# A change to a kernel

A Trainium2 kernel in Tile for eight cores. Each change is traced through the code before it is run; then its result is given, and at the end why.

## The inputs

From the reference program:

~~~python
D_MODEL = 2048
BATCH = 1
SEQ = 256
DEPTH = 1
D_MIX = D_MODEL
D_ATTN = D_MIX // 2
D_SSM = D_MIX - D_ATTN
HEAD_DIM = 128
N_HEADS = D_ATTN // HEAD_DIM
N_KV = 2
HEADS_PER_KV = N_HEADS // N_KV
D_KV = N_KV * HEAD_DIM
CMP_LEN = 32
CMP_STRIDE = 16
CMP_HIDDEN = HEAD_DIM
SEL_BLOCK = 64
N_SELECT = 16
WINDOW = 512
WIN_Q_BLOCK = 128
SEL_Q_BLOCK = 32
N_BUCKETS = 32
MAX_DISTANCE = 128
SSM_GROUP = 16
SSM_GROUPS = D_SSM // SSM_GROUP
SSM_STATE = 64
D_FF = 5632
EPS = 1e-6
N_IN = D_ATTN + 6 * D_KV + 3 * N_HEADS + D_SSM
NEG = -1e30
kernel_name = "hymba_nsa_s5_macaron_block"
~~~

The reference program's inputs, by name, type and shape, before any split over the cores:

~~~text
x: bfloat16 [1, 256, 2048]
ffn1_norm: bfloat16 [1, 2048]
ffn1_w1: bfloat16 [1, 2048, 5632]
ffn1_w3: bfloat16 [1, 2048, 5632]
ffn1_w2: bfloat16 [1, 5632, 2048]
mix_norm: bfloat16 [1, 2048]
w_in: bfloat16 [1, 2048, 3608]
cmp_pe_k: bfloat16 [1, 32, 128]
cmp_w1_k: bfloat16 [1, 4096, 128]
cmp_b1_k: bfloat16 [1, 128]
cmp_w2_k: bfloat16 [1, 128, 128]
cmp_pe_v: bfloat16 [1, 32, 128]
cmp_w1_v: bfloat16 [1, 4096, 128]
cmp_b1_v: bfloat16 [1, 128]
cmp_w2_v: bfloat16 [1, 128, 128]
rel_bias: bfloat16 [32, 8]
ssm_lam_re: bfloat16 [1, 64, 64]
ssm_lam_im: bfloat16 [1, 64, 64]
ssm_log_step: bfloat16 [1, 64]
ssm_b_re: bfloat16 [1, 64, 64, 16]
ssm_b_im: bfloat16 [1, 64, 64, 16]
ssm_c_re: bfloat16 [1, 64, 16, 64]
ssm_c_im: bfloat16 [1, 64, 16, 64]
ssm_d: bfloat16 [1, 1024]
glu_w: bfloat16 [1, 1024, 1024]
glu_b: bfloat16 [1, 1024]
w_out: bfloat16 [1, 2048, 2048]
ffn2_norm: bfloat16 [1, 2048]
ffn2_w1: bfloat16 [1, 2048, 5632]
ffn2_w3: bfloat16 [1, 2048, 5632]
ffn2_w2: bfloat16 [1, 5632, 2048]
final_norm: bfloat16 [2048]
~~~

## The kernel

This version passes the check below. Parts that the changes do not touch are left out, as marked.

~~~python
import math
LOG = []
import ml_dtypes
import numpy as np
import concourse.bass as bass
from concourse import mybir
BF = mybir.dt.bfloat16
HF = mybir.dt.float16
F32 = mybir.dt.float32
ACT = mybir.ActivationFunctionType
ALU = mybir.AluOpType
AX = mybir.AxisListType
MESH = ("core_a", "core_b", "hbm")
NH = 2
T = 256 // NH
EPS = 1e-6
PS = 2.0 ** -6
NEG = -1e30
MAGIC = 12582912.0
GC = math.sqrt(2.0 / math.pi)
L = 8
DEPTH = 2
C = 32
Cn = C // NH
ORDER = ("D1B D2A finA D2B fssA fs2A *6 aA finB *20 nA n2A bA fssB fs2B e1A e5A e2A e6A bB aB sA c5A nB "
         "n2B s2A s3A peA c6A e2B e6B e1B e5B dA yA e3A gA g4A c5B gtB c6B y2A y4A kA gtA dB e3B *4 "
         "g2A qA k2A e4A gB g4B qB hA tA e4B t2A t3A sB h2A h4A kB *33 h3A s2B s3B pA p2A g2B tB "
         "oA k2B zA z2A z3A t2B t3B yB hB *6 wA pB y2B y4B w2A p2B w3A h2B h4B *23 w4A w5A *4 h3B "
         "zB oB TA *6 U0A wB z2B z3B NA N2A w2B w3B U1A E0A X0A w4B w5B U2A U1B NB N2B E1A X1A U0B "
         "E2A X2A U2B U3A E2B X2B U4A E3A X3A U5B E1B X1B F1A E4A X4A U5A F2A E5A X5A U4B U3B E0B X0B F3A "
         "F1B E5B X5B E4B X4B E3B X3B RA OA TB F2B F3B RB OB ")
def input_shard_spec():
    col3 = (None, None, MESH)
    return {
        "ffn1_w1": col3, "ffn1_w3": col3, "ffn1_w2": col3,
        "ffn2_w1": col3, "ffn2_w3": col3, "ffn2_w2": col3,
        "mix_norm": (None, MESH), "ffn2_norm": (None, MESH), "final_norm": (MESH,),
        "rel_bias": (None, MESH),
        "ssm_lam_re": (None, MESH, None), "ssm_lam_im": (None, MESH, None),
        "ssm_log_step": (None, MESH),
        "ssm_b_re": (None, MESH, None, None), "ssm_b_im": (None, MESH, None, None),
        "ssm_c_re": (None, MESH, None, None), "ssm_c_im": (None, MESH, None, None),
        "ssm_d": (None, MESH), "glu_w": col3, "glu_b": (None, MESH), "w_out": col3,
    }
def _buckets():
    d = np.arange(256)
    nf = np.maximum(d, 1).astype(np.float32)
    large = 16 + (np.log(nf / np.float32(16)) / np.float32(math.log(8.0)) * np.float32(16)).astype(np.int32)
    large = np.minimum(large, 31)
    return np.where(d < 16, d, large)
def _consts():
    idn = np.eye(128, dtype=np.float32)
    cst = np.zeros((128, 297), np.float32)
    cst[:, 0:128] = np.eye(128)[::-1]
    s = np.arange(128)
    cst[:, 128:256] = ((s[:, None] // 64) == ((s[None, :] % 32) // 16))
    cst[:, 256:265] = np.arange(9)[None]
    cst[:, 265:297] = 8.0 * np.arange(32)[None]
    oh = np.zeros((33, 512), np.float32)
    bk = _buckets()
    for k in range(512):
        dist = 255 - k
        oh[bk[dist] if dist >= 0 else 32, k] = 1.0
    b = ml_dtypes.bfloat16
    return idn.astype(b), cst.astype(b), oh.astype(b)
def kernel(tc, ins, outs):
    nc = tc.nc
    V, S, G, PE, Q = nc.vector, nc.scalar, nc.gpsimd, nc.tensor, nc.sync
    out = outs[0]
    id_np, cst_np, oh_np = _consts()
    id_d = nc.inline_tensor(id_np, "id_tab")
    cst_d = nc.inline_tensor(cst_np, "cst_tab")
    oh_d = nc.inline_tensor(oh_np, "oh_tab")
    pid = Q.partition_id()
    pG = pid // 4
    pj = pid % 4
    vG = V.partition_id() // 4
    P = tc.tile_pool
    with P(name="w", bufs=1) as wp, P(name="a", bufs=1) as ap, P(name="tmp", bufs=1) as tp, \
            P(name="psA", bufs=4, space=bass.MemoryType.PSUM) as psA, \
            P(name="psB", bufs=3, space=bass.MemoryType.PSUM) as psB, \
            P(name="psW", bufs=1, space=bass.MemoryType.PSUM) as psW, \
            P(name="dr", bufs=1, space=bass.MemoryType.DRAM) as dp:
        def pa(shape, dt=F32, tag="A"):
            pool = psA if tag == "A" else psB
            return pool.tile(shape, dt, tag=tag, name="ps" + tag)
        hr = range(NH)
        rs = [ap.tile([128, 8, 256], HF, name=f"rs{h}") for h in hr]
        hg = [ap.tile([128, 8, 256], HF, name=f"hg{h}") for h in hr]
        ss1 = [ap.tile([128, 8, 1], F32, name=f"ss1_{h}") for h in hr]
        ss2 = [ap.tile([128, 8, 1], F32, name=f"ss2_{h}") for h in hr]
        ss3 = [ap.tile([128, 8, 1], F32, name=f"ss3_{h}") for h in hr]
        nbs = [(0, 7), (7, 8)]
        cpall = [ap.tile([128, 8, 2 * nbs[h][1]], F32, name=f"cpall{h}") for h in hr]
        hall = [[ap.tile([128, 8, 2 * T], HF, name=f"hall{h}_{g}") for g in range(3)] for h in hr]
        def part(h, g, n, dt=None):
            v = hall[h][g][:].rearrange("p r t -> p (r t)")[:, n * 8 * T:(n + 1) * 8 * T]
            if dt is not None:
                v = v.bitcast(dt)
            return v.rearrange("p (r t) -> p r t", r=8)
        def piece(h, i, split=False):
            if split and i // 2 == 1:
                return part(h, 1, i % 2)
            return hall[h][i // 2][:, :, (i % 2) * T:(i % 2) * T + T]
        kvall = [part(h, 1, 0) for h in hr]
        aall = [part(h, 1, 1) for h in hr]
        yall = [part(h, 2, 0, BF) for h in hr]
        sall = [part(h, 2, 1, BF) for h in hr]
        shared = []
        for grp in (hg, hall[0], hall[1], ss1, ss2, ss3, cpall):
            shared += [t[:] for t in grp]
        with tc.collective(replica_groups=[list(range(8))], shared_outs=shared, sems=18 * NH) as cc, \
                tc.manual_schedule():
            semi = [0]
            def send(dst, src, **kw):
                s = cc.sems[semi[0]]
                semi[0] += 1
                inc = cc.remote_dma_broadcast_einops(dst, src, remote_sem=s, **kw)
                cc.wait_inc(s, inc, acquire=[dst])
            def bcast(dst, src):
                f = " ".join("abc"[:len(src.shape) - 1])
                send(dst, src, repeat=f"R p {f} -> S p R {f}")
            def a2a(dst, src):
                send(dst, src, rearrange="R p S f -> S p R f")
            dmas = []
            def ld(o, i, depth=0):
                d = Q.dma_start(out=o, in_=i)
                if depth < 0:
                    return
                if depth:
                    tc.add_manual_dep(d.ins, dmas[-depth].ins.name,
                                      mybir.DependencyInfo(mybir.DependencyClass.Sync, mybir.DependencyReason.DATA),
                                      reason="load queue depth")
                dmas.append(d)
            idb = ap.tile([128, 128], BF, name="idb")
            idf = ap.tile([128, 128], F32, name="idf")
            idh = ap.tile([128, 128], HF, name="idh")
            onesf = ap.tile([128, 128], F32, name="onesf")
            onesb = ap.tile([128, 1], BF, name="onesb")
            mhalf = ap.tile([128, 2], F32, name="mhalf")
            cst = ap.tile([128, 297], BF, name="cst")
            jb = cst[:, 0:128]
            xoT = ap.tile([128, 2, 256], F32, name="xoT")
            h1 = ap.tile([128, 2, 256], F32, name="h1")
            R1 = ap.tile([128, 256], F32, name="R1")
            hid1 = ap.tile([128, NH, 6, T], HF, name="hid1")
            wu = wp.tile([128, 16, 128], BF, name="wu")
            wkv = wp.tile([128, 16, 128], BF, name="wkv")
            wc = wp.tile([128, 16, 67], BF, name="wc")
            wq = wp.tile([128, 16, 128], BF, name="wq")
            ep_ctx = P(name="early", bufs=1)
            ep = ep_ctx.__enter__()
            xr = ep.tile([128, 2, 2048], BF, name="xr")
            g1r = ep.tile([16, 128], BF, name="g1r")
            b1b = ap.tile([128, 2], BF, name="b1b")
            cw2 = ap.tile([128, 2, 128], BF, name="cw2")
            gm = ap.tile([128, 2, 2], BF, name="gm")
            gfb = ap.tile([128, 256], BF, name="gfb")
            lam = ep.tile([128, 2, 4], BF, name="lam")
            lsb = ep.tile([128, 4], BF, name="lsb")
            bcz = ep.tile([128, 2, 4, 2, 16], BF, name="bcz")
            cl = ep.tile([128, 2, 2, 64], BF, name="cl")
            dcol = ap.tile([128, 2], BF, name="dcol")
            rb = ap.tile([33, 1], BF, name="rb")
            ohb = ep.tile([33, 512], BF, name="ohb")
            xo = ep.tile([128, 2, 256], BF, name="xo")
# ... lines 167 to 170 left out
            peT = ap.tile([64, 2, 32], BF, name="peT")
# ... lines 172 to 174 left out
            def w13_tiles(sfx):
                return (wp.tile([128, 16, 768], BF, name="w13a" + sfx, tag="w13a"),
                        wp.tile([128, 16, 640], BF, name="w13b" + sfx, tag="w13b"))
            def w13_loads(w, n1, n3):
                v1 = ins[n1][0].rearrange("(j p) c -> p j c", p=128)
                v3 = ins[n3][0].rearrange("(j p) c -> p j c", p=128)
                res = [[], []]
                for kc in range(4):
                    ks = slice(kc * 4, kc * 4 + 4)
                    res[0].append([(w[0][:, ks, 0:384], v1[:, ks, 0:384]), (w[0][:, ks, 384:768], v3[:, ks, 0:384])])
                    res[1].append([(w[1][:, ks, 0:320], v1[:, ks, 384:704]), (w[1][:, ks, 384:640], v3[:, ks, 384:640])])
                res[1][0].insert(0, (w[1][:, :, 320:384], v3[:, :, 640:704]))
                return res
            def wsl(w, k, i, b):
                if i < 3:
                    return w[0][:, k, b * 384 + i * 128:b * 384 + i * 128 + 128]
                if i < 5:
                    return w[1][:, k, b * 384 + (i - 3) * 128:b * 384 + (i - 3) * 128 + 128]
                return w[1][:, k, 256:384]
            def w2_tiles(sfx):
                return [wp.tile([128, 8, 256], BF, name=f"w2_{i}{sfx}", tag=f"w2_{i}") for i in range(6)]
            def w2_load(w2, nm, depth):
                v = ins[nm][0].rearrange("(r q) c -> q r c", q=704)
                for i in range(6):
                    n = 128 if i < 5 else 64
                    ld(w2[i][0:n, :, :], v[i * 128:i * 128 + n, :, :], depth)
            w13 = w13_tiles("x")
            l1 = w13_loads(w13, "ffn1_w1", "ffn1_w3")
            w2 = w2_tiles("x")
            def small(o, i):
                G.dma_start(out=o, in_=i)
            for a, nm in enumerate(("re", "im")):
                small(lam[:, a, :], ins["ssm_lam_" + nm][0].rearrange("(m two) p -> (two p) m", two=2))
            for two in range(2):
                sl = slice(64 * two, 64 * two + 64)
                small(lsb[sl, :], ins["ssm_log_step"][0].rearrange("(m two) -> two m", two=2)[two, :].partition_broadcast(64))
            for two in range(2):
                sl = slice(64 * two, 64 * two + 64)
                for a, nm in enumerate(("re", "im")):
                    small(bcz[sl, a, :, two, :], ins["ssm_b_" + nm][0].rearrange("(m two) p h -> two p m h", two=2)[two])
            small(rb[0:32, :], ins["rel_bias"][:, :])
            small(ohb[:], oh_d[:, :])
            small(dcol[:, 0:1], ins["ssm_d"].rearrange("o f -> f o"))
            small(dcol[:, 1:2], ins["glu_b"].rearrange("o f -> f o"))
            for a, nm in enumerate(("mix_norm", "ffn2_norm")):
                small(gm[:, a, :], ins[nm][0].rearrange("(m p) -> p m", p=128))
            for a, nm in enumerate(("k", "v")):
                small(b1b[:, a:a + 1], ins["cmp_b1_" + nm].rearrange("o f -> f o"))
            ld(idb[:], id_d[:, :])
            ld(g1r[:], ins["ffn1_norm"][0].rearrange("(j p) -> j p", p=128))
            ld(xr[:, :, 0:512], xv[:, :, 0:512])
            ld(xr[:, :, 512:1024], xv[:, :, 512:1024])
            ld(cst[:], cst_d[:, :])
            for kc in range(4):
                for o, i in l1[0][kc]:
                    ld(o, i, 4)
                if kc < 2:
                    ld(xr[:, :, (kc + 2) * 512:(kc + 3) * 512], xv[:, :, (kc + 2) * 512:(kc + 3) * 512], 3)
                if kc == 1:
                    for a, nm in enumerate(("re", "im")):
                        clv = ins["ssm_c_" + nm][0].rearrange("g h p -> (g h) p")
                        ld(cl[:, a, :, :], clv.unsqueeze(1).broadcast_to([128, 2, 64]), -1)
            for kc in range(4):
                for o, i in l1[1][kc]:
                    ld(o, i, 4)
            ld(xo[:], xv[:, :, bass.ds(pid * 256, 256)], -1)
            for a, nm in enumerate(("k", "v")):
                ld(cw2[:, a, :], ins["cmp_w2_" + nm][0], -1)
            for a, nm in enumerate(("k", "v")):
                ld(peT[32 * a:32 * a + 32, a, :],
                   ins["cmp_pe_" + nm][0].rearrange("l d -> d l")[bass.ds(pj * 32, 32), :], -1)
            ld(gfb[:], ins["final_norm"][:].partition_broadcast(128), -1)
            w2_load(w2, "ffn1_w2", 2)
            win = ins["w_in"][0].rearrange("(j p) c -> p j c", p=128)
            for q_ in range(2):
                ks = slice(8 * q_, 8 * q_ + 8)
                ld(wu[:, ks, :], win[:, ks, bass.ds(2584 + pid * 128, 128)], DEPTH)
            ld(wc[:, :, 0:32], win[:, :, bass.ds(1024 + pG * 128 + pj * 32, 32)], DEPTH)
            ld(wc[:, :, 32:64], win[:, :, bass.ds(1280 + pG * 128 + pj * 32, 32)], DEPTH)
            ld(wc[:, :, 64:67], win[:, :, bass.ds(2560 + pid * 3, 3)], DEPTH)
            def rstd_from(ssq, n):
                ms = tp.tile([128, n], F32, name="ms", tag="ms", bufs=2)
                V.tensor_scalar(ms[:], ssq, PS * PS / 2048.0, PS * PS * EPS, ALU.mult, ALU.add)
                r = tp.tile([128, n], F32, name="rs", tag="rs", bufs=2)
                G.tensor_tensor(r[:], ms[:], mhalf[:, 0:n], op=ALU.pow)
                return r
            def bcast_rows(r, n, R, c0):
                ps = pa([128, n * 128], F32)
                for i in range(n):
                    dg = tp.tile([128, 128], F32, name="dg", tag="dg", bufs=2)
                    V.tensor_scalar(dg[:], idf[:], r[:, i:i + 1], None, ALU.mult)
                    PE.matmul(ps[:, i * 128:(i + 1) * 128], onesf[:], dg[:], start=True, stop=True)
                S.copy(R[:, c0:c0 + n * 128], ps[:])
            def hid_a(psg, psu, Rg, Ru, n, w):
                g_ = tp.tile([128, 256], F32, name="g_", tag="g_", bufs=2)
                V.tensor_tensor(g_[0:n, 0:w], psg, Rg, op=ALU.mult)
                th = tp.tile([128, 256], F32, name="th", tag="th", bufs=2)
                S.activation(th[0:n, 0:w], g_[0:n, 0:w], ACT.Tanh, scale=0.5)
                u_ = tp.tile([128, 256], F32, name="u_", tag="u_", bufs=2)
                V.scalar_tensor_tensor(u_[0:n, 0:w], psu, PS, Ru, ALU.mult, ALU.mult)
                return g_, th, u_
            def hid_b(gu, dst, n, w):
                g_, th, u_ = gu
                V.scalar_tensor_tensor(g_[0:n, 0:w], th[0:n, 0:w], 1.0, g_[0:n, 0:w], ALU.add, ALU.mult)
                gv, uv = g_[0:n, 0:w], u_[0:n, 0:w]
                if w == 256:
                    gv, uv = gv.rearrange("p (h t) -> p h t", h=NH), uv.rearrange("p (h t) -> p h t", h=NH)
                V.tensor_tensor(dst, gv, uv, op=ALU.mult)
            def hid_evict(psg, psu, Rg, Ru, dst, n, w):
                hid_b(hid_a(psg, psu, Rg, Ru, n, w), dst, n, w)
            V.tensor_copy(idf[:], idb[:])
            V.tensor_copy(idh[:], idb[:])
            g1ps = pa([128, 16], BF)
            PE.transpose(g1ps[:], g1r[:], idb[0:16, 0:16])
            g1 = ap.tile([128, 16], F32, name="g1")
            V.tensor_scalar(g1[:], g1ps[:], PS, None, ALU.mult)
            xT = ep.tile([128, 16, 256], HF, name="xT")
            def xtrans(c):
                for kq in (2 * c, 2 * c + 1):
                    ps = pa([128, 2, 256], BF)
                    for k in range(2):
                        for tt in range(2):
                            PE.transpose(ps[:, k, tt * 128:tt * 128 + 128], xr[:, tt, (kq * 2 + k) * 128:(kq * 2 + k + 1) * 128], idb[:])
                    if kq % 2 == 0 or c >= 2:
                        V.tensor_tensor(xT[:, kq * 2:kq * 2 + 2, :], ps[:],
                                        g1[:, kq * 2:kq * 2 + 2].unsqueeze(2).broadcast_to([128, 2, 256]), op=ALU.mult)
                    else:
                        for k in range(2):
                            S.activation(xT[:, kq * 2 + k, :], ps[:, k, :], ACT.Copy, scale=g1[:, kq * 2 + k:kq * 2 + k + 1])
            sq0 = tp.tile([128, 2], F32, name="sq0")
            R0 = R1
            def xstats():
                for tt in range(2):
                    junk = ep.tile([128, 2048], BF, name="junk", tag="jk")
                    S.activation(junk[:], xr[:, tt, :], ACT.Square, accum_out=sq0[:, tt:tt + 1])
                return rstd_from(sq0[:], 2)
            def up1(accs, tiles, ks, korder=True):
                def mm(k, a_, i):
                    for b in range(2 if i < 5 else 1):
                        PE.matmul(a_[:, b * 256:(b + 1) * 256], wsl(w13, k, i, b), xT[:, k, :],
                                  start=(k == 0 and b == 0), stop=(k == 15 and (b == 1 or i == 5)))
                if korder:
                    for k in ks:
                        for a_, i in zip(accs, tiles):
                            mm(k, a_, i)
                else:
                    for a_, i in zip(accs, tiles):
                        for k in ks:
                            mm(k, a_, i)
            def hid1_evict(a_, i):
                if i < 5:
                    hid_evict(a_[:, 0:256], a_[:, 256:512], R0[:], R0[:], hid1[:, :, i, :], 128, 256)
                else:
                    hid_evict(a_[0:64, 0:256], a_[64:128, 0:256], R0[0:64, :], R0[64:128, :], hid1[0:64, :, 5, :], 64, 256)
            dcf = ap.tile([128, 2], F32, name="dcf")
            H = ap.tile([128, 384], BF, name="H")
            cmask = ap.tile([128, 15], F32, name="cmask")
            A = ap.tile([128, 2, 9, 4], F32, name="Apow")
            Gn = ap.tile([128, 2, 9, 128], BF, name="Gn")
            ET = ap.tile([128, 2, 8, 128], BF, name="ET")
            Kd = ap.tile([128, 8, 128], BF, name="Kd")
            cosR = ap.tile([128, NH, 4, Cn], F32, name="cosR")
            sO = ap.tile([128, 2, NH, 4, Cn], F32, name="sO")
            rho = ap.tile([128, 2, 4, Cn], F32, name="rho")
            gmf = ap.tile([128, 2, 2], F32, name="gmf")
            D_ = {}
            def cpow_g():
                cpow, Cm = D_["g"]
                for q0 in (0, 3, 6):
                    cpow(G, Gn, q0, q0 + 3, Cm, 3, "b", True)
                    yield
            def prep():
                def t4(name, n=4):
                    return ep.tile([128, n], F32, name=name)
                lamf = ep.tile([128, 2, 4], F32, name="lamf")
                V.tensor_copy(lamf[:], lam[:])
                lre, lim = lamf[:, 0, :], lamf[:, 1, :]
                st = t4("st")
                S.activation(st[:], lsb[:], ACT.Exp)
                zz, thn = t4("zz"), t4("thn")
                V.tensor_tensor(zz[:], lre, st[:], op=ALU.mult)
                V.scalar_tensor_tensor(thn[:], lim, 1.0 / (2.0 * math.pi), st[:], ALU.mult, ALU.mult)
                magn = ep.tile([128, 9, 4], F32, name="magn")
                V.tensor_tensor(magn[:], zz[:].unsqueeze(1).broadcast_to([128, 9, 4]), cst[:, 256:265].unsqueeze(2).broadcast_to([128, 9, 4]), op=ALU.mult)
# ... lines 359 to 362 left out
                vv = ep.tile([128, 41, 4], F32, name="vv")
                V.tensor_tensor(vv[:], thn[:].unsqueeze(1).broadcast_to([128, 41, 4]), mult, op=ALU.mult)
                trig = ep.tile([128, 3, 41, 4], F32, name="trig")
                rnd = ep.tile([128, 41, 4], F32, name="rnd")
                for a, (sc, of) in enumerate(((1.0, 0.0), (1.0, 0.25), (0.5, 0.0))):
                    va = ep.tile([128, 41, 4], F32, name="va", tag="va", bufs=2)
# ... lines 369 to 397 left out
                Bb = ep.tile([128, 2, 4, 32], F32, name="Bb")
                bt = ep.tile([128, 4, 32], F32, name="bt")
# ... lines 400 to 405 left out
                Bbb = ep.tile([128, 2, 128], BF, name="Bbb")
                V.tensor_copy(Bbb[:], Bb[:].rearrange("p a m x -> p a (m x)"))
                yield
                Cm = ep.tile([128, 2, 4, 32], F32, name="Cm")
# ... lines 410 to 413 left out
                Cn2 = ep.tile([128, 4, 32], F32, name="Cn2")
                V.tensor_scalar(Cn2[:], Cm[:, 1], -1.0, None, ALU.mult)
                En = ep.tile([128, 2, 8, 128], BF, name="En", tag="jk")
                def cpow(E, dst, n0, n, X, nch, tg, conj=False):
                    for q0 in range(n0, n, nch):
# ... lines 419 to 424 left out
                        t1 = ep.tile(shp, F32, name="t1", tag="cp1" + tg)
                        t2 = ep.tile(shp, F32, name="t2", tag="cp2" + tg)
# ... lines 427 to 445 left out
                V.tensor_copy(dcf[:, 0:1], dcol[:, 0:1])
                V.tensor_scalar(dcf[:, 1:2], dcol[:, 1:2], 0.5, None, ALU.mult)
                kps = pa([128, 8, 32], F32)
                for m in range(4):
# ... lines 450 to 456 left out
                for h in hr:
                    jsl = slice(9 + h * Cn, 9 + h * Cn + Cn)
                    V.tensor_copy(cosR[:, h], cosT[:, jsl, :].rearrange("p j m -> p m j"))
                    V.tensor_copy(sO[:, 0, h], sinT[:, jsl, :].rearrange("p j m -> p m j"))
                V.tensor_scalar(sO[:, 1], sO[:, 0], -1.0, None, ALU.mult)
                V.tensor_copy(rho[:], magn[:, 8, :].unsqueeze(1).unsqueeze(3).broadcast_to([128, 2, 4, Cn]))
                V.memset(rho[:, :, :, 0], 0.0)
                yield
            def prep_bias():
                ps = pa([1, 512], F32)
                PE.matmul(ps[:], rb[:], ohb[:], start=True, stop=True)
                wv = ep.tile([1, 512], BF, name="wv")
                S.copy(wv[:], ps[:])
                wvd = dp.tile([1, 512], BF, name="wvd")
# ... lines 471 to 477 left out
                PE.matmul(psm[:], jb, H[:, 159:384:16], start=True, stop=True)
                V.tensor_scalar(cmask[:], psm[:], -1e29, None, ALU.is_gt)
                yield
                V.tensor_scalar(gmf[:], gm[:], PS, None, ALU.mult)
                for mt in range(2):
                    ps = pa([128, 256], BF)
# ... lines 484 to 487 left out
            def send_hg(h, hres, gidx):
                c0 = h * T
                hgs = tp.tile([128, 2, T], HF, name="hgs", tag="hgs", bufs=2)
                V.tensor_tensor(hgs[:], hres[:, :, c0:c0 + T], gmf[:, gidx, :].unsqueeze(2).broadcast_to([128, 2, T]), op=ALU.mult)
                bcast(hg[h][:], hgs[:].rearrange("p m t -> p (m t)"))
            def ss_sq(h, hres):
                c0 = h * T
                sq = tp.tile([128, 2, T], BF, name="sq", tag="sq", bufs=2)
                S.activation(sq[:], hres[:, :, c0:c0 + T], ACT.Square)
                return sq
            def send_ss(h, sq, ssdst):
                ps = pa([128, 1], F32, "B")
                for mt in range(2):
                    PE.matmul(ps[:], sq[:, mt, :], onesb[:], start=(mt == 0), stop=(mt == 1))
                sv = tp.tile([128, 1], F32, name="sv", tag="sv", bufs=2)
                V.tensor_scalar(sv[:], ps[:], PS * PS / 2048.0, PS * PS * EPS / 8.0, ALU.mult, ALU.add)
                bcast(ssdst[:], sv[:])
            def rstd_recv(ssall):
                s = tp.tile([128, 1], F32, name="ssum", tag="ssum", bufs=2)
                V.tensor_reduce(s[:], ssall[:].rearrange("p r f -> p (r f)"), axis=AX.X, op=ALU.add)
                r = tp.tile([128, 1], F32, name="rs1", tag="rs1", bufs=2)
                G.tensor_tensor(r[:], s[:], mhalf[:, 0:1], op=ALU.pow)
                return r
            def rstd_rows(r, h, R):
                ps = pa([128, 128], F32, "B")
                PE.matmul(ps[:], r[:, 0:1].broadcast_to([128, 128]), idf[:], start=True, stop=True)
                S.copy(R[:, h * T:h * T + T], ps[:])
            D = [{}, {}]
            def hid_send(h, i, n):
                dst = piece(h, i, True) if n == 1 else hall[h][i // 2][:]
                bcast(dst, hid1[:, h, i:i + n, :].rearrange("p i t -> p (i t)"))
            def dn(h, rows):
                if 0 in rows:
                    D[h]["dacc"] = pa([128, 2, T], F32, "B")
                for i in rows:
                    kp = 128 if i < 5 else 64
                    src = piece(h, i, True)
                    for r in range(8):
                        for mt in range(2):
                            PE.matmul(D[h]["dacc"][:, mt, :], w2[i][0:kp, r, mt * 128:mt * 128 + 128], src[0:kp, r, :],
                                      start=(i == 0 and r == 0 and mt == 0), stop=(i == 5 and r == 7 and mt == 1))
            def fin1(h):
                sl = slice(h * T, h * T + T)
                V.scalar_tensor_tensor(h1[:, :, sl], D[h]["dacc"][:], 0.25 / PS, xoT[:, :, sl], ALU.mult, ALU.add)
                send_hg(h, h1, 0)
            def run(g, n=1):
                for _ in range(n):
                    next(g)
# ... lines 536 to 555 left out
            bcast_rows(r0, 2, R0, 0)
            for a_, i in zip(accs0, [0, 1, 2]):
                hid1_evict(a_, i)
            for h in hr:
                hid_send(h, 0, 2)
# ... lines 561 to 568 left out
            up1(accs1, [3, 4, 5], range(10, 16), False)
            for a_, i in zip(accs1, [3, 4, 5]):
                hid1_evict(a_, i)
                if i == 3:
                    hid_send(0, 3, 1)
# ... lines 574 to 579 left out
            run(pr, 2)
            ep_ctx.__exit__(None, None, None)
            lp_ctx = P(name="late", bufs=1)
            lp = lp_ctx.__enter__()
            cw = lp.tile([64, 32, 128], BF, name="cw", tag="cw")
            glw = lp.tile([128, 8, 128], BF, name="glw")
            wo = lp.tile([128, 16, 256], BF, name="wo", tag="wo")
            U4 = lp.tile([128, 4, 256], BF, name="U4")
            G.memset(U4[:], 0.0)
            kcz = lp.tile([64, 2, 256], HF, name="kcz")
# ... lines 590 to 611 left out
            pec = lp.tile([128, 2], F32, name="pec")
            def s_pe(h):
                ps = pa([128, 2], F32, "B")
                for l in range(32):
                    PE.matmul(ps[:], cw[:, l, :], peT[:, :, l], start=(l == 0), stop=(l == 31))
                V.tensor_copy(pec[:], ps[:])
            uT = lp.tile([128, 256], BF, name="uT")
            qT = lp.tile([128, 256], HF, name="qT")
            glg = lp.tile([128, 256], F32, name="glg")
            Zs = lp.tile([128, 2, 4], F32, name="Zs")
            Xs = lp.tile([128, 2, 4, 32], BF, name="Xs")
            kvo = lp.tile([128, 4, 256], HF, name="kvo")
            vtok = lp.tile([128, 2, 2, 128], HF, name="vtok")
            kcT = lp.tile([128, 15], HF, name="kcT")
            hcv = lp.tile([128, 2, 15], HF, name="hcv")
            h2 = lp.tile([128, 2, 256], F32, name="h2")
            R2 = R1
            def gelu_a(src, n, w):
                q_ = lp.tile([128, T], F32, name="gq", tag="gq", bufs=3)[:, 0:w]
                V.scalar_tensor_tensor(q_[0:n, :], src, GC * 0.044715, src, ALU.mult, ALU.mult)
                V.scalar_tensor_tensor(q_[0:n, :], q_[0:n, :], GC, src, ALU.add, ALU.mult)
                S.activation(q_[0:n, :], q_[0:n, :], ACT.Tanh)
                return q_
            def gelu_b(q_, src, dst, n):
                V.scalar_tensor_tensor(dst, q_[0:n, :], 1.0, src, ALU.add, ALU.mult)
            SL = [slice(0, T), slice(T, 2 * T)]
            def proj(h, w, M):
                ps = pa([128, T], F32)
                for k in range(16):
                    PE.matmul(ps[0:M, :], w[:, k, 0:M], hg[h][:, k // 2, (k % 2) * 128:(k % 2) * 128 + 128], start=(k == 0), stop=(k == 15))
                return ps
            def s_a(h):
                D[h]["pu"] = proj(h, wu, 128)
            def s_b(h):
                D[h]["pc"] = proj(h, wc, 67)
            def s_d(h):
                D[h]["pk"] = proj(h, wkv, 128)
            def s_q(h):
                D[h]["pq"] = proj(h, wq, 128)
            def s_n(h):
                D[h]["r"] = rstd_recv(ss1[h])
            def s_n2(h):
                rstd_rows(D[h]["r"], h, R1)
            def s_e1(h):
                sl, pu = SL[h], D[h]["pu"]
                V.tensor_tensor(uT[:, sl], pu[:], R1[:, sl], op=ALU.mult)
            def s_e5(h):
                sl = SL[h]
                for m in range(4):
                    msl = slice(32 * m, 32 * m + 32)
                    if m < 2:
                        V.tensor_copy(U4[msl, m, sl], uT[msl, sl])
                    else:
                        S.copy(U4[msl, m, sl], uT[msl, sl])
            def s_e2(h):
                sl, pc = SL[h], D[h]["pc"]
                V.tensor_tensor(kcz[0:32, 0, sl], pc[0:32, :], R1[0:32, sl], op=ALU.mult)
                V.tensor_tensor(kcz[32:64, 1, sl], pc[32:64, :], R1[32:64, sl], op=ALU.mult)
            def s_e6(h):
                sl, pc = SL[h], D[h]["pc"]
                V.tensor_tensor(glg[64:67, sl], pc[64:67, :], R1[64:67, sl], op=ALU.mult)
            def s_e3(h):
                kvs = lp.tile([128, T], HF, name="kvs", tag="kvs", bufs=2)
                V.tensor_tensor(kvs[:], D[h]["pk"][:], R1[:, SL[h]], op=ALU.mult)
                bcast(kvall[h], kvs[:])
            def s_e4(h):
                V.scalar_tensor_tensor(qT[:, SL[h]], D[h]["pq"][:], 128.0 ** -0.5, R1[:, SL[h]], ALU.mult, ALU.mult)
            def s_s(h):
                sl = SL[h]
                sps = pa([128, 2, 4, Cn], F32, "B")
                first = True
                for a in range(2):
                    for i in range(L):
                        for m in range(4):
                            PE.matmul(sps[:, a, m, :], ET[:, a, L - 1 - i, :], U4[:, m, sl].rearrange("p (j i) -> p j i", i=L)[:, :, i],
                                      start=first, stop=(a == 1 and m == 3 and i == L - 1))
                            first = False
                D[h]["sps"] = sps
            def s_s2(h):
                j0, sps = h * Cn, D[h]["sps"]
                tA = tp.tile([128, 2, 4 * Cn], F32, name="tA", tag="tA", bufs=2)
                tB = tp.tile([128, 2, 4 * Cn], F32, name="tB", tag="tB", bufs=2)
                sv_ = sps[:].rearrange("p a m j -> p a (m j)")
                cb = cosR[:, h].rearrange("p m j -> p (m j)").unsqueeze(1).broadcast_to([128, 2, 4 * Cn])
                s0 = sO[:, 0, h].rearrange("p m j -> p (m j)").unsqueeze(1).broadcast_to([128, 2, 4 * Cn])
                V.tensor_tensor(tA[:], sv_, cb, op=ALU.mult)
                V.tensor_tensor(tB[:], sv_, s0, op=ALU.mult)
                V.tensor_tensor(tA[:, 0], tA[:, 0], tB[:, 1], op=ALU.add)
                V.tensor_tensor(tA[:, 1], tA[:, 1], tB[:, 0], op=ALU.subtract)
                t4_ = tA[:].rearrange("p a (m j) -> p a m j", m=4)
                if h > 0:
                    tC = tp.tile([128, 2, 4], F32, name="tC", tag="tC")
                    V.tensor_tensor(tC[:], Zs[:], rho[:, :, :, 1], op=ALU.mult)
                    V.tensor_tensor(t4_[:, :, :, 0], t4_[:, :, :, 0], tC[:], op=ALU.add)
                D[h]["tA"], D[h]["tB"] = tA, tB
            def s_s3(h):
                j0, tA, tB = h * Cn, D[h]["tA"], D[h]["tB"]
                cb = cosR[:, h].rearrange("p m j -> p (m j)").unsqueeze(1).broadcast_to([128, 2, 4 * Cn])
                zt = tp.tile([128, 2, 4 * Cn], F32, name="zt", tag="zt", bufs=2)
                V.tensor_tensor_scan(zt[:].rearrange("p a f -> p (a f)"), rho[:].rearrange("p a m j -> p (a m j)"),
                                     tA[:].rearrange("p a f -> p (a f)"), 0.0, ALU.mult, ALU.add)
                if h == 0:
                    V.tensor_copy(Zs[:], zt[:].rearrange("p a (m j) -> p a m j", m=4)[:, :, :, Cn - 1])
                V.tensor_tensor(tA[:], zt[:], cb, op=ALU.mult)
                V.tensor_tensor(tB[:], zt[:], sO[:, :, h].rearrange("p a m j -> p a (m j)"), op=ALU.mult)
                for a in range(2):
                    V.tensor_tensor(Xs[:, a, :, j0:j0 + Cn], tA[:, a].rearrange("p (m j) -> p m j", m=4),
                                    tB[:, 1 - a].rearrange("p (m j) -> p m j", m=4), op=ALU.add)
            def s_c5(h):
                n0, nb = nbs[h]
                cps = pa([128, 2, nb], F32)
                for l in range(32):
                    q0 = 16 * n0 + l
                    PE.matmul(cps[:], cw[:, l, :], kcz[:, :, q0:q0 + 16 * (nb - 1) + 1:16], start=(l == 0), stop=(l == 31))
                D[h]["cps"] = cps
            def s_c6(h):
                nb, cps = nbs[h][1], D[h]["cps"]
                cpv = tp.tile([128, 2, nb], F32, name="cpv", tag="cpv", bufs=2)
                V.tensor_tensor(cpv[:], cps[:], pec[:].unsqueeze(2).broadcast_to([128, 2, nb]), op=ALU.add)
                bcast(cpall[h][:], cpv[:].rearrange("p a n -> p (a n)"))
# ... lines 732 to 745 left out
            def s_y2(h):
                yps = D[h]["yps"]
                ys = tp.tile([128, T], BF, name="ys", tag="ys", bufs=2)
                yf = lp.tile([128, T], F32, name="yf", tag="yf", bufs=2)
                S.copy(yf[:], yps[:].rearrange("p j i -> p (j i)"))
                D[h]["ys"], D[h]["yf"] = ys, yf
                D[h]["yq"] = gelu_a(yf[:], 128, T)
            def s_y4(h):
                ys = D[h]["ys"]
                gelu_b(D[h]["yq"], D[h]["yf"][:], ys[:], 128)
                bcast(yall[h], ys[:])
            def s_k(h):
                sl = SL[h]
                V.tensor_copy(kvo[:, :, sl], kvall[h][:, bass.ds(vG * 4, 4), :])
            def s_k2(h):
                sl = SL[h]
                psv = pa([128, 2, 128], HF, "B")
                for b in range(2):
                    PE.transpose(psv[:, b, :], kvo[:, 2 * b + 1, sl], idh[:])
                S.copy(vtok[:, :, h, :], psv[:])
            def s_gt(h):
                sl = SL[h]
                psg = pa([128, 3], F32, "B")
                PE.transpose(psg[:], glg[64:67, sl], idf[64:67, 64:67])
                gt = tp.tile([128, 3], F32, name="gt", tag="gt", bufs=2)
                S.activation(gt[:], psg[:], ACT.Tanh, scale=0.5)
                V.tensor_scalar(gt[:], gt[:], 0.5, 0.5, ALU.mult, ALU.add)
                D[h]["gt"] = gt
            def s_t(h):
                sl, ns = SL[h], 128 * (h + 1)
                sp2 = pa([128, 2, 256], F32, "B")
                hb_ = H[:, 128 - 128 * h:128 - 128 * h + ns]
                PE.matmul(sp2[:, :, 0:ns], jb, hb_.unsqueeze(1).broadcast_to([128, 2, ns]), start=True, stop=False)
                for b in range(2):
                    PE.matmul(sp2[:, b, 0:ns], qT[:, sl], kvo[:, 2 * b, 0:ns], start=False, stop=(b == 1))
                D[h]["sp2"] = sp2
            def s_t2(h):
                ns, sp2, gt = 128 * (h + 1), D[h]["sp2"], D[h]["gt"]
                mx = tp.tile([128, 2], F32, name="mx", tag="mx", bufs=2)
                V.tensor_reduce(mx[:], sp2[:, :, 0:ns], axis=AX.X, op=ALU.max, negate=True)
                sm = tp.tile([128, 2], F32, name="sm", tag="sm", bufs=2)
                pb = lp.tile([128, 2, 256], HF, name="pb", tag="pb", bufs=2)
                for b in range(2):
                    S.activation(pb[:, b, 0:ns], sp2[:, b, 0:ns], ACT.Exp, bias=mx[:, b:b + 1], accum_out=sm[:, b:b + 1])
                D[h]["pb"], D[h]["sm"] = pb, sm
            def s_t3(h):
                sm, gt = D[h]["sm"], D[h]["gt"]
                V.tensor_scalar(sm[:], sm[:], 1e-30, None, ALU.max)
                V.reciprocal(sm[:], sm[:])
                dgs = lp.tile([128, 2, 128], HF, name="dgs", tag="dgs", bufs=2)
                for b in range(2):
                    V.tensor_scalar(dgs[:, b, :], idh[:], sm[:, b:b + 1], gt[:, 1 + b:2 + b], ALU.mult, ALU.mult)
                D[h]["dgs"] = dgs
            def s_p(h):
                pb, dgs = D[h]["pb"], D[h]["dgs"]
                pst = pa([128, 2, 2, 128], F32, "B")
                for b in range(2):
                    for s_ in range(h + 1):
                        PE.matmul(pst[:, b, s_, :], pb[:, b, s_ * 128:s_ * 128 + 128], dgs[:, b, :],
                                  start=(b == 0 and s_ == 0), stop=(b == 1 and s_ == h))
                D[h]["pst"] = pst
            def s_p2(h):
                pst = D[h]["pst"]
                pT = lp.tile([128, 2, 2, 128], HF, name="pT", tag="pT", bufs=2)
                S.copy(pT[:, :, 0:h + 1, :], pst[:, :, 0:h + 1, :])
                D[h]["pT"] = pT
            def s_g(h):
                n0, nb = nbs[h]
                hs_ = tp.tile([128, 2, nb], F32, name="chs", tag="chs", bufs=2)
                hsum = tp.tile([128, 2 * nb], F32, name="hsum", tag="hsum", bufs=2)
                V.tensor_reduce(hsum[:], cpall[h][:, bass.ds(vG * 4, 4), :].rearrange("p r f -> p f r"), axis=AX.X, op=ALU.add)
                V.tensor_tensor(hs_[:], hsum[:].rearrange("p (a n) -> p a n", a=2), b1b[:].unsqueeze(2).broadcast_to([128, 2, nb]), op=ALU.add)
                D[h]["hs"] = hs_
                D[h]["gq"] = gelu_a(hs_[:].rearrange("p a n -> p (a n)"), 128, 2 * nb)
            def s_g4(h):
                n0, nb = nbs[h]
                V.scalar_tensor_tensor(hcv[:, :, n0:n0 + nb], D[h]["gq"].rearrange("p (a n) -> p a n", a=2), 1.0, D[h]["hs"][:], ALU.add, ALU.mult)
            def s_g2(h):
                n0, nb = nbs[h]
                nn = n0 + nb
                psk = pa([128, nb], F32)
                PE.matmul(psk[:], cw2[:, 0, :], hcv[:, 0, n0:n0 + nb], start=True, stop=True)
                V.tensor_scalar(kcT[:, n0:n0 + nb], psk[:], 0.5, None, ALU.mult)
                psv2 = pa([15, 128], F32)
                PE.matmul(psv2[0:nn, :], hcv[:, 1, 0:nn], cw2[:, 1, :], start=True, stop=True)
                vcb = lp.tile([15, 128], HF, name="vcb", tag="vcb", bufs=2)
                V.tensor_scalar(vcb[0:nn, :], psv2[0:nn, :], 0.5, None, ALU.mult)
                D[h]["vcb"] = vcb
            def s_h(h):
                sl, nn = SL[h], sum(nbs[h])
                psc = pa([128, 15], F32, "B")
                o_ = 159 - 128 * h
                PE.matmul(psc[:, 0:nn], jb, H[:, o_:o_ + 16 * (nn - 1) + 1:16], start=True, stop=False)
                PE.matmul(psc[:, 0:nn], qT[:, sl], kcT[:, 0:nn], start=False, stop=True)
                D[h]["psc"] = psc
            def s_h2(h):
                nn, psc, gt = sum(nbs[h]), D[h]["psc"], D[h]["gt"]
                mxc = tp.tile([128, 1], F32, name="mxc", tag="mxc", bufs=2)
                V.tensor_reduce(mxc[:], psc[:, 0:nn], axis=AX.X, op=ALU.max, negate=True)
                smc = tp.tile([128, 1], F32, name="smc", tag="smc", bufs=2)
                sc_ = tp.tile([128, 15], F32, name="sc_", tag="sc_", bufs=2)
                pcb = tp.tile([128, 15], HF, name="pcb", tag="pcb", bufs=2)
                D[h]["smc"], D[h]["sc"], D[h]["pcb"] = smc, sc_, pcb
                if h == 0:
                    S.activation(sc_[:, 0:nn], psc[:, 0:nn], ACT.Exp, bias=mxc[:])
                else:
                    S.activation(sc_[:, 0:nn], psc[:, 0:nn], ACT.Exp, bias=mxc[:], accum_out=smc[:])
            def s_h4(h):
                nn, gt, smc, sc_, pcb = sum(nbs[h]), D[h]["gt"], D[h]["smc"], D[h]["sc"], D[h]["pcb"]
                if h == 0:
                    V.tensor_tensor(sc_[:, 0:nn], sc_[:, 0:nn], cmask[:, 0:nn], op=ALU.mult)
                    V.tensor_reduce(smc[:], sc_[:, 0:nn], axis=AX.X, op=ALU.add)
                V.tensor_scalar(smc[:], smc[:], 1e-30, None, ALU.max)
                V.reciprocal(smc[:], smc[:])
                V.tensor_scalar(pcb[:, 0:nn], sc_[:, 0:nn], smc[:], gt[:, 0:1], ALU.mult, ALU.mult)
            def s_h3(h):
                nn, pcb = sum(nbs[h]), D[h]["pcb"]
                pstc = pa([15, 128], HF, "B")
                PE.transpose(pstc[0:nn, :], pcb[:, 0:nn], idh[:])
                pcT = tp.tile([15, 128], HF, name="pcT", tag="pcT", bufs=2)
                S.copy(pcT[0:nn, :], pstc[0:nn, :])
                D[h]["pcT"] = pcT
            def s_o(h):
                nn, vcb, pcT, pT = sum(nbs[h]), D[h]["vcb"], D[h]["pcT"], D[h]["pT"]
                aps = pa([128, T], F32)
                first = True
                for b in range(2):
                    for s_ in range(h + 1):
                        PE.matmul(aps[:], vtok[:, b, s_, :], pT[:, b, s_, :], start=first, stop=False)
                        first = False
                PE.matmul(aps[:], vcb[0:nn, :], pcT[0:nn, :], start=False, stop=True)
                asb = lp.tile([128, T], HF, name="asb", tag="asb", bufs=2)
                S.activation(asb[:], aps[:], ACT.Copy, scale=4.0)
                bcast(aall[h], asb[:])
            def s_z(h):
                zps = pa([128, T], F32)
                for r in range(8):
                    PE.matmul(zps[:], glw[:, r, :], yall[h][:, r, :], start=(r == 0), stop=(r == 7))
                D[h]["zps"] = zps
            def s_z2(h):
                zps, ys = D[h]["zps"], D[h]["ys"]
                zt2 = tp.tile([128, T], F32, name="zt2", tag="zt2", bufs=2)
                S.activation(zt2[:], zps[:], ACT.Tanh, bias=dcf[:, 1:2], scale=0.25)
                D[h]["zt2"] = zt2
            def s_z3(h):
                ssb = lp.tile([128, T], BF, name="ssb", tag="ssb", bufs=2)
                V.scalar_tensor_tensor(ssb[:], D[h]["zt2"][:], 1.0, D[h]["ys"][:], ALU.add, ALU.mult)
                bcast(sall[h], ssb[:])
            def wo_mm(h, src, k0, first):
                for k in range(8):
                    for mt in range(2):
                        PE.matmul(D[h]["wacc"][:, mt, :], wo[:, k0 + k, mt * 128:(mt + 1) * 128], src[:, k, :],
                                  start=(first and k == 0 and mt == 0), stop=(not first and k == 7 and mt == 1))
            def s_w(h):
                D[h]["wacc"] = pa([128, 2, T], F32)
                wo_mm(h, aall[h], 0, True)
            def s_w2(h):
                wo_mm(h, sall[h], 8, False)
            def s_w3(h):
                V.scalar_tensor_tensor(h2[:, :, SL[h]], D[h]["wacc"][:], 0.25, h1[:, :, SL[h]], ALU.mult, ALU.add)
                send_hg(h, h2, 1)
            def s_w4(h):
                D[h]["sq"] = ss_sq(h, h2)
            def s_w5(h):
                send_ss(h, D[h]["sq"], ss2[h])
            h2t = lp.tile([128, 2, 256], F32, name="h2t")
            def f_n(h):
                D[h]["r"] = rstd_recv(ss2[h])
            def f_t(h):
                ps = pa([128, 2, 128], F32, "B")
                for mt in range(2):
                    PE.transpose(ps[:, mt, :], h2[:, mt, SL[h]], idf[:])
                S.copy(h2t[:, h, :], ps[:].rearrange("p a b -> p (a b)"))
            def f_u(h, i):
                a_ = D[h]["u%d" % i] = pa([128, 2, T], F32)
                for b in range(2 if i < 5 else 1):
                    for k in range(16):
                        PE.matmul(a_[:, b, :], wsl(w13n, k, i, b), hg[h][:, k // 2, (k % 2) * 128:(k % 2) * 128 + 128],
                                  start=(k == 0 and b == 0), stop=(k == 15 and (b == 1 or i == 5)))
            hid2 = [hid1[:, h] for h in hr]
            def f_e(h, i):
                a_, sl = D[h]["u%d" % i], SL[h]
                Rs = R2[:, sl]
                if i < 5:
                    D[h]["gu%d" % i] = hid_a(a_[:, 0, :], a_[:, 1, :], Rs, Rs, 128, T)
                else:
                    D[h]["gu%d" % i] = hid_a(a_[0:64, 0, :], a_[64:128, 0, :], Rs[0:64, :], Rs[64:128, :], 64, T)
            def f_x(h, i):
                n = 128 if i < 5 else 64
                hid_b(D[h]["gu%d" % i], hid2[h][0:n, i, :], n, T)
                D[h].setdefault("hdone", set()).add(i)
                if i ^ 1 in D[h]["hdone"]:
                    i0 = i - i % 2
                    bcast(hall[h][i // 2][:], hid2[h][:, i0:i0 + 2, :].rearrange("p i t -> p (i t)"))
            def f_d(h, g):
                if g == 0:
                    D[h]["facc"] = pa([128, 256], F32, "B")
                for i in (2 * g, 2 * g + 1):
                    kp = 128 if i < 5 else 64
                    for r in range(8):
                        PE.matmul(D[h]["facc"][:], piece(h, i)[0:kp, r, :], w2n[i][0:kp, r, :],
                                  start=(i == 0 and r == 0), stop=(i == 5 and r == 7))
            fdst = hg
            def f_r(h):
                ps = D[h]["facc"]
                V.scalar_tensor_tensor(h2t[:, h, :], ps[:], 0.25 / PS, h2t[:, h, :], ALU.mult, ALU.add)
                jk = tp.tile([128, 256], F32, name="jk", tag="jk2", bufs=2)
                s3 = tp.tile([128, 1], F32, name="s3", tag="s3", bufs=2)
                S.activation(jk[:], h2t[:, h, :], ACT.Square, accum_out=s3[:])
                fs = lp.tile([128, 256], HF, name="fs", tag="fs", bufs=2)
                V.scalar_tensor_tensor(fs[:], h2t[:, h, :], PS, gfb[:], ALU.mult, ALU.mult)
                sv = tp.tile([128, 1], F32, name="sv3", tag="sv", bufs=2)
                V.tensor_scalar(sv[:], s3[:], PS * PS / 2048.0, PS * PS * EPS / 8.0, ALU.mult, ALU.add)
                bcast(ss3[h][:], sv[:])
                bcast(fdst[h][:], fs[:])
            def f_o(h):
                r = rstd_recv(ss3[h])
                ov = lp.tile([128, 8, 256], BF, name="osb", tag="cw" if h else "wo")
                S.activation(ov[:, 6:8, :], fdst[h][:, 6:8, :], ACT.Copy, scale=r[:, 0:1])
                V.tensor_scalar(ov[:, 0:6, :], fdst[h][:, 0:6, :], r[:, 0:1], None, ALU.mult)
                Q.dma_start(out=out[0, h * 128:(h + 1) * 128, :], in_=ov[:].rearrange("p r c -> p (r c)"))
            steps = {"D1": lambda h: dn(h, (0, 1, 2)), "D2": lambda h: dn(h, (3, 4, 5)),
                     "fin": fin1, "fss": lambda h: D[h].__setitem__("sq", ss_sq(h, h1)), "fs2": lambda h: send_ss(h, D[h]["sq"], ss1[h]),
                     "pe": s_pe, "a": s_a, "b": s_b, "d": s_d, "q": s_q, "n": s_n, "e1": s_e1, "e2": s_e2, "e3": s_e3, "e4": s_e4,
                     "s": s_s, "s2": s_s2, "c5": s_c5, "c6": s_c6, "y": s_y, "y2": s_y2, "k": s_k, "k2": s_k2, "gt": s_gt, "t": s_t,
                     "t2": s_t2, "p": s_p, "p2": s_p2, "g": s_g, "g2": s_g2, "h": s_h, "h2": s_h2, "h3": s_h3, "o": s_o,
                     "z": s_z, "z2": s_z2, "w": s_w, "w2": s_w2, "w3": s_w3, "w4": s_w4,
                     "N": f_n, "N2": lambda h: rstd_rows(D[h]["r"], h, R2), "n2": s_n2, "e5": s_e5, "e6": s_e6, "s3": s_s3, "y4": s_y4, "t3": s_t3, "g4": s_g4, "h4": s_h4, "z3": s_z3, "w5": s_w5, "T": f_t, "F1": lambda h: f_d(h, 0), "F2": lambda h: f_d(h, 1), "F3": lambda h: f_d(h, 2), "R": f_r, "O": f_o}
            for i_ in range(6):
                steps["U%d" % i_] = lambda h, i=i_: f_u(h, i)
                steps["E%d" % i_] = lambda h, i=i_: f_e(h, i)
                steps["X%d" % i_] = lambda h, i=i_: f_x(h, i)
            warm_ps = psW.tile([128, 128], F32, name="warm_ps")
            def warm(n):
                for _ in range(n):
                    PE.matmul(warm_ps[:], idb[:], idb[:], start=True, stop=True)
            for st in ORDER.split():
                if st[0] == "*":
                    warm(int(st[1:]))
                    continue
                LOG.append((st, nc.next_id()))
                steps[st[:-1]]("AB".index(st[-1]))
            LOG.append(('end', nc.next_id()))
            lp_ctx.__exit__(None, None, None)
~~~

## The check

Each version is built for the chip and then run in the instruction-level simulator with its race detector on. The run must end, and the outputs must be finite and agree with the reference within bounds. A version can fail by a data race, a semaphore race, a deadlock, NaN or inf, wrong values, a read of memory that it has not written, or a refusal by the build. The simulator fills memory that was never written with NaN and refuses most reads of bytes that still belong to an earlier tile. Tile gives a tile its slot at its first write; tiles of one tag take their slots in the order in which the code first writes them, while other ready work may be reordered; a deadlock over slots is found when the kernel is built.

## Change 1, to the kernel above

~~~diff
--- before.py
+++ after.py
@@ -22,13 +22,13 @@
 DEPTH = 2
 C = 32
 Cn = C // NH
-ORDER = ("D1B D2A finA D2B fssA fs2A *6 aA finB *20 nA n2A bA fssB fs2B e1A e5A e2A e6A bB aB sA c5A nB "
-         "n2B s2A s3A peA c6A e2B e6B e1B e5B dA yA e3A gA g4A c5B gtB c6B y2A y4A kA gtA dB e3B *4 "
-         "g2A qA k2A e4A gB g4B qB hA tA e4B t2A t3A sB h2A h4A kB *33 h3A s2B s3B pA p2A g2B tB "
-         "oA k2B zA z2A z3A t2B t3B yB hB *6 wA pB y2B y4B w2A p2B w3A h2B h4B *23 w4A w5A *4 h3B "
-         "zB oB TA *6 U0A wB z2B z3B NA N2A w2B w3B U1A E0A X0A w4B w5B U2A U1B NB N2B E1A X1A U0B "
-         "E2A X2A U2B U3A E2B X2B U4A E3A X3A U5B E1B X1B F1A E4A X4A U5A F2A E5A X5A U4B U3B E0B X0B F3A "
-         "F1B E5B X5B E4B X4B E3B X3B RA OA TB F2B F3B RB OB ")
+ORDER = ("D1B D2A finA fssA D2B fs2A finB fssB aA nA fs2B n2A bA e1A e6A nB e2A aB bB n2B e1B e5A c5A e2B "
+         "gtA peA e6B c6A c5B c6B e5B gA sA dA s2A g4A gtB e3A dB gB s3A sB g4B s2B qA e4A e3B g2A "
+         "kA yA s3B hA qB y2A h2A tA t2A kB e4B g2B k2A y4A yB hB h4A tB y2B t3A pA h2B p2A h3A "
+         "t2B y4B zA k2B oA t3B pB z2A h4B z3A p2B h3B zB oB z2B z3B wA w2A w3A TA w4A wB w2B w5A "
+         "w3B w4B U2A NA w5B TB N2A NB U0A U1A E2A X2A U0B E0A E1A N2B U1B E0B U2B U5A U3A X0A X1A E1B "
+         "U5B E2B X1B E5A E3A U4A F1A X0B U3B X5A E5B X3A E4A F2A U4B X2B X4A E3B X5B X3B F3A F1B E4B F2B "
+         "X4B F3B RA OA RB OB ")
 def input_shard_spec():
     col3 = (None, None, MESH)
     return {
~~~

### Trace

**Step 1. The diff.** There is one hunk, the string `ORDER`. It permutes the steps of `steps` and drops every `*n` token, so `warm` is never called. No shape, slice, tag, buffer count or semaphore count changes. What moves is the order of first writes into `psA` (4 slots), `psB` (3), the `tp`/`lp` tags, and the order of the `send` calls that take `cc.sems`.

**Step 2. Completeness.** Is a step lost? Each of the two halves has U0–U5, E0–E5, X0–X5, F1–F3, N, N2, T, R and O, and the attention and SSM steps all appear for A and B. `D1A` is in neither string, so its call lies in the left-out lines. The number of sends is unchanged against `sems=18 * NH` = 36, and all cores run the same order, so each index names the same buffer everywhere. Dropping `warm` leaves `warm_ps` neither written nor read, so nothing waits on it.

**Step 3. Is each value made before its reader?**
- `nA n2A` precede `e1A e6A e2A`; `n2B` precedes `e1B`, `e2B` and `e6B`.
- `peA` (`pec`) precedes `c6A`. `c5A` reads `kcz` up to column 31+96 = 127, which `e2A` writes. `c5B` starts at 112 and follows `e2B`.
- `s3A` writes `Zs` and precedes `s2B`, which reads it in `V.tensor_tensor(tC[:], Zs[:], ...)`.
- `c6 → g → g4 → g2` holds for both halves; `hA` follows `g2A e4A`, and `hB` follows `g2B e4B`.
- `tB` reads `kvo` 0:256 after `kA kB`. `oA` follows `h3A p2A k2A`; `oB` follows `h3B p2B k2B`.
- `N2A` precedes `E2A`; `N2B` precedes `E0B`. `TA`, `TB` precede `RA`, `RB`.

No read of unwritten memory appears here. The inside of `s_y` is partly left out, so its own reads are not judged.

**Step 4. Remote overwrites.** Can a broadcast land on bytes another core still reads? `e3` overwrites `kvall`, the former piece 2. It needs `proj` on `hg[h]` from all cores, and each core sends that in `fin1` after its `dacc` is complete, hence after D1 and D2. `w3` overwrites `hg[h]`. It needs `aall` and `sall` from every core. `aall` depends on the `q`, `d` and `b` projections through `qT`, `kvo` and `gt`; `sall` depends on `a` through `ys`. The X broadcasts over `hall` need `hg` from every core's `w3`, which follows `w` and `w2`. `RA` writes `hg` after `F3A`, which needs all three hidden pairs from every core and so all its U steps. The dataflow orders each of these, whichever order the string gives.

**Step 5. PSUM tag B, three slots.** Start: `dacc` A and B, then `finA` frees one before `fs2A`. `spsA` lives from `sA` to `s2A`; `spsB` from `sB` to `s2B`. Tightest point: `hB` (`psc`), `tB` (`sp2`), `pA` (`pst`) = 3, then `h2B` frees one and `p2A` another before `h3A`. Later `facc` A and B are two. It fits.

**Step 6. PSUM tag A, four slots.** The early projections hold at most about three. In the last FFN: U2A 1, U0A 2, U1A 3, E2A 2, U0B 3, E0A 2, E1A 1, U1B 2, E0B 1, U2B 2, U5A 3, U3A 4 (U1B, U2B, U5A, U3A). E1B gives 3, U5B 4, E2B 3, E5A 2, E3A 1, U4A 2, U3B 3. Never five, so this count closes.

**Step 7. The tags that E and X share.** `hid_a` opens `g_`, `th` and `u_`, each with `bufs=2`. All three are read again in `hid_b`, which only X calls: `V.scalar_tensor_tensor(g_[0:n, 0:w], th[0:n, 0:w], 1.0, ...)` and `V.tensor_tensor(dst, gv, uv, op=ALU.mult)`. A slot therefore stays taken from E to its X. The old string has each X directly after its E (`E0A X0A`, `E1A X1A`, `E2B X2B`), so one set was live.

Now by hand, slots 0 and 1 of `g_`:
- `E2A X2A`: one set opened and closed.
- `E0A`: slot taken, 1 live. `E1A`: slot taken, 2 live.
- `E0B`: a third `g_` is first written by `V.tensor_tensor(g_[0:n, 0:w], psg, Rg, op=ALU.mult)`. Both slots belong to E0A and E1A. Their last readers are in `X0A` and `X1A`, which come after `E0B U2B U5A U3A` in the string.

The first write of `E0B` is on VectorE and needs the release of E0A's or E1A's `g_`. That release needs `X0A`, also on VectorE and later. The Trainium skill's PSUM page ("Engine vs sequencer instructions") states that the VectorE queue is strict FIFO. If instructions are issued in the written order, `X0A` sits behind the instruction that waits for it.

**Step 8. Could the scheduler lift X0A ahead?** `X0A` needs no new slot and no result of `E0B`, so a scheduler free to pull other ready work forward would resolve this. But the body runs under `tc.manual_schedule()`, whose purpose is read here as keeping the written order; nothing printed defines it more closely. On that reading the cycle is closed.

**Step 9. Does it recur?** After `X0A X1A`, live sets are E0B and E1B. `E2B` comes before `X1B`: three again. Then `E5A` comes with E0B and E2B live, and `E3A` makes four, since `X0B` is still ahead. So several points exceed two slots.

**Step 10. Other tags.** `rs1`: `nA n2A nB n2B` and `NA N2A NB N2B`, at most one or two live. `sq`: `fs2A` precedes `fssB`, `w5A` precedes `w4B`. `gq` has three slots: `gA g4A gB g4B y2A … y4A … y2B` keeps at most two live. `tA`, `tB`, `pb`, `dgs`, `gt`, `ys` and `yf` have one tile per half for two slots. `osb` takes the `wo` and `cw` slots after their readers. These close.

**Step 11. Weighing.** Remote ordering, PSUM slots and producers hold. The one fault is the third live `g_`/`th`/`u_` set at `E0B` against `bufs=2`, with its releases in later VectorE instructions. The forecast is a slot deadlock found at build; the doubt is whether the manual schedule still permits `X0A` to move ahead.

Verdict before the run: it deadlocks (chance of passing: 27 in 100).

### Result

The version deadlocked.

~~~text
concourse.bass_interp.DeadlockException: Deadlock detected!
Tile g__2245 (needed by I-2246, InstTensorTensor from kernel.py::270) is waiting for a slot of tag 'g_' (without tag= or offset=, a tile's tag is its name) of pool 'tmp' (bufs=2); all of that tag's slots are held by g__2193, g__2200.
Tile psA_2304 (needed by I-2305, InstMatmult from kernel.py::923) is waiting for a slot of tag 'A' of pool 'psA' (bufs=4); all of that tag's slots are held by psA_2159, psA_2211, psA_2252, psA_2286.
If the tiles on a line above must be live at the same time, raise bufs= for their tag or give some of them another tag.
Core 0, ins I-2248, InstActivation from kernel.py::272 deadlocked waiting for instruction I-2246, InstTensorTensor from kernel.py::270 to complete in instruction I-2248
Core 0, ins I-2250, InstTensorScalarPtr from kernel.py::274 deadlocked waiting for instruction I-2246, InstTensorTensor from kernel.py::270 to start in instruction I-2250
Core 0, ins I-2306, InstMatmult from kernel.py::923 deadlocked waiting for instruction I-2305, InstMatmult from kernel.py::923 to start in instruction I-2306
Core 0, ins I-2307, InstMatmult from kernel.py::923 deadlocked waiting for instruction I-2306, InstMatmult from kernel.py::923 to start in instruction I-2307
Core 0, ins I-2313, InstMatmult from kernel.py::923 deadlocked waiting for instruction I-2312, InstMatmu
~~~

## Trying a fix

Step 7 found it: `g__2245` is E0B's `g_`, and `g__2193`, `g__2200` are those of E0A and E1A. `psA_2304` is U3A's tile, stuck behind U0B, U1B, U2B and U5A because E0B cannot run. Six X tokens must precede the E that needs their slots, including step 9's repeats.

~~~diff
--- before.py
+++ after.py
@@ -27,6 +27,6 @@
          "kA yA s3B hA qB y2A h2A tA t2A kB e4B g2B k2A y4A yB hB h4A tB y2B t3A pA h2B p2A h3A "
          "t2B y4B zA k2B oA t3B pB z2A h4B z3A p2B h3B zB oB z2B z3B wA w2A w3A TA w4A wB w2B w5A "
-         "w3B w4B U2A NA w5B TB N2A NB U0A U1A E2A X2A U0B E0A E1A N2B U1B E0B U2B U5A U3A X0A X1A E1B "
-         "U5B E2B X1B E5A E3A U4A F1A X0B U3B X5A E5B X3A E4A F2A U4B X2B X4A E3B X5B X3B F3A F1B E4B F2B "
+         "w3B w4B U2A NA w5B TB N2A NB U0A U1A E2A X2A U0B E0A E1A N2B U1B X0A E0B U2B U5A U3A X1A E1B "
+         "U5B X1B E2B X0B E5A X5A E3A U4A F1A U3B X3A E5B X2B E4A F2A U4B X4A E3B X5B X3B F3A F1B E4B F2B "
          "X4B F3B RA OA RB OB ")
 def input_shard_spec():
~~~

The live sets become 0A 1A, 1A 0B, 0B 1B, 0B 2B, 2B 5A, 2B 3A, 2B 5B, 5B 4A, 5B 3B: never above `bufs=2`. No space is added, U and E keep their order, so tag A still peaks at four, and every F follows its pair of X. Each moved broadcast still follows its own U and E. A race elsewhere in the permuted string, hidden by this deadlock, is the remaining risk. Chance of passing: 84 in 100.

The patched version passed the check.

The run confirms that six `X` tokens moved earlier remove the slot deadlock with `bufs=2`, in the simulator; the patched version was not run on a chip. The patch cures the fault and keeps the rest of the permutation. It gives up some distance between `E` and `X`: `X5A` now directly follows `E5A`. "Six X tokens must precede" is too strong: by the count of live sets, three moves are enough, `X0A` before `E0B`, `X0B` before `E2B` and `X2B` before `E3A`, with the other `X` tokens left where change 1 has them (not run); and `bufs=2` itself was a choice.

## Why change 1 failed

The deciding rule, from the check's description and the message, is that a tile waits at its first write while its tag's slots are all held, and, where `tc.manual_schedule()` keeps the written order, a release in a later step of the same engine's queue cannot end the wait. Before the change, each `X` stood directly after its `E` in `ORDER`, so one set was live at a time and two slots sufficed.

On a chip. The build stops while the instructions are being ordered, so no program exists and nothing reaches a chip.

The trace in hindsight. The forecast was right, and by the real cause. Step 7's walk, step 9's further points (three at `E2B`, four at `E3A`) and step 6's PSUM count recount correctly. Step 6 holds only if `E0B` runs; with it stuck, `U3A` finds four slots taken. In the patched version `E0B` runs, and the run met no shortage of tag `A`.

Two false details, without effect on the fault: step 2, "the attention and SSM steps all appear for A and B", since `pe` appears only as `peA`, in both strings; and step 7, that only X calls `hid_b`, since `hid_evict` calls it too, directly after `hid_a`, for the first FFN before the loop over `ORDER`.

Step 8 rested on a guess about `tc.manual_schedule()`; the result settles that `X0A` was not lifted ahead. Step 3 left `s_y` unjudged; its definition is left out entirely, not "partly".

To carry over. When a change reorders the steps of a manually scheduled kernel, count for each tag the tiles live between first write and last use along the new order, and compare with `bufs`, treating a release as unavailable where it stands behind the waiting write in the same in-order queue, or depends on that write or on work behind it.
